# A change to a kernel

A Trainium2 kernel in raw Bass. Each change is traced through the code before it is run; then its result is given, and at the end why.

## The inputs

From the reference program:

~~~python
D_MODEL = 1024
BATCH = 1
SEQ = 512
DEPTH = 2
D_MLSTM = D_MODEL
N_MLSTM_HEADS = 4
MLSTM_HEAD_DIM = D_MLSTM // N_MLSTM_HEADS
D_CONV = D_MODEL
N_CONV_GROUPS = 8
D_MIX = D_MLSTM + D_CONV
D_IN_PROJ = 2 * D_MLSTM + 2 * D_CONV
MLSTM_CONV_K = 4
CONFORMER_CONV_K = 31
CHUNK = 128
D_FF = 4 * D_MODEL
N_ADA = 6
EPS = 1e-6
DEPTH_2 = 1
HEAD_DIM = 64
A_HEADS = 8
A_KV_HEADS = 2
IDX_HEADS = 8
IDX_DIM = 64
TOPK_MAX = 256
B_HEADS = 8
B_KV_HEADS = 2
WINDOW = 128
Q_BLOCK = 128
D_FF_2 = 4 * D_MODEL
ROPE_THETA = 10000.0
RMS_EPS = 1e-6
LN_EPS = 1e-6
A_Q = A_HEADS * HEAD_DIM
A_KV = A_KV_HEADS * HEAD_DIM
IDX_Q = IDX_HEADS * IDX_DIM
B_Q = B_HEADS * HEAD_DIM
B_KV = B_KV_HEADS * HEAD_DIM
SPLIT_SIZES = (A_Q, A_KV, A_KV, IDX_Q, IDX_DIM, IDX_HEADS, B_Q, B_KV, B_KV, D_MODEL, D_MODEL)
D_IN = sum(SPLIT_SIZES)
_drawn_inputs = setup_inputs
def setup_inputs(seed=0):
    out = dict(first_inputs(seed))
    for name, value in second_inputs(seed + 1).items():
        if name != "x":
            out[name + "_2"] = value
    return out
def setup_inputs(seed=0):
    import zlib
    import numpy as np
    out = dict(_drawn_inputs(seed))
    spreads = {}
    factors = {'b_conv_m': 4.332,
     'g_mh': 3.299,
     'b_dw': 3.629,
     'b_cn': 6.398,
     'attn_norm_w_2': 5.682,
     'idx_k_norm_w_2': 8.0,
     'idx_k_norm_b_2': 8.0,
     'sinks_2': 33.28,
     'mlp_norm_w_2': 3.331,
     'final_norm_w_2': 8.011}
    for name, (base, spread) in spreads.items():
        noise = np.random.default_rng([zlib.crc32(name.encode()), seed]).standard_normal(out[name].shape)
        drawn = base * np.exp(spread * noise) if base else spread * noise
        out[name] = __import__('jax').numpy.asarray(drawn.astype(out[name].dtype))
    for name, factor in factors.items():
        out[name] = (out[name] * factor).astype(out[name].dtype)
    return out
~~~

## The kernel

This version passes the check below. Parts that the changes do not touch are left out, as marked.

~~~python
from contextlib import ExitStack
import numpy as np
import concourse.bass as bass
from concourse import mybir
ALU = mybir.AluOpType
ACT = mybir.ActivationFunctionType
F32 = mybir.dt.float32
F32R = mybir.dt.float32r
P = 128
T = 512
D = 1024
NT = D // P
LAYERS = 2
HEADS = 4
# ... lines 15 to 20 stand in the diff
CHAINED = 6
SHARED = 6
SHARES = NT - SHARED
TAP_TILE = 2
TAPS = (CONV_C - 1) * SHARES
TAPS_FROM = 11
RING = 4
KC = 4
# ... lines 29 to 36 left out
FF_TILES = 16
LAYER_TILES = O_FF + FF * FF_TILES
ADA_FIRST, ADA_GLU, ADA_UNITS, ADA_GROUP = 4, 8, 12, 3
FIRST_UNITS = (0, 2, 1, 3)
V_BADA, V_GPREM, V_GPOSTM, V_GPREF, V_GPOSTF, V_BCM, V_GMH, V_BDW, V_GCN, V_BCN = 0, 48, 56, 64, 72, 80, 88, 96, 104, 112
V_WCM, V_WDW = 128, 160
PARAM_DMAS = 15
class Signal:
    def __init__(self, sem, layer=0, group=0):
        self.sem, self.layer, self.group = sem, layer, group
# ... lines 47 to 58 left out
        self.eng, self.sem, self.n, self.loops, self.began = eng, sem, 0, [], []
    def did(self, instruction):
        instruction.then_inc(self.sem, 1)
        self.n += 1
        return self.n
    def wait(self, n=None):
        v = self.n if n is None else n
        for register, per in self.loops:
            v = register * per + v
        self.eng.wait_ge(self.sem, v)
# ... lines 69 to 72 left out
        _, per = self.loops.pop()
# ... lines 74 to 80 left out
        rows, columns = at
# ... lines 82 to 95 left out
    def chunk(self, tiles, finished=()):
        for at, n in finished:
# ... lines 98 to 125 left out
def o_head(h, e):
    return O_HEAD + 4 * h + e
# ... lines 128 to 165 left out
P_SCORES, P_GATE = 6, 9
# ... lines 167 to 204 left out
def program(nc, w, out):
    ctx = ExitStack()
    with ctx:
        def sb(name, shape, dt=F32):
            return ctx.enter_context(nc.sbuf_tensor(name, shape, dt))
        def ps(name):
            return ctx.enter_context(nc.psum_tensor(name, [P, T], F32))
        def sem(name):
            return ctx.enter_context(nc.semaphore(name))
        SLOT = NT * T
        HEAD_ROOM, ROWS_ROOM = 256, 248
        AROW, XROW = T + CONV_C - 1, T + CONV_M - 1
        SA, SB_, SC, SD = 0, SLOT, 2 * SLOT, 3 * SLOT
        SE = SD + NT * AROW
        SF = SE + NT * XROW + ROWS_ROOM
        SG, SH = SF + SLOT, SF + 2 * SLOT
# ... lines 221 to 227 left out
        region_f, region_r = Region(slots_f, starts), Region(slots_r, starts)
        def tile(slot, t, n=T):
            return region_f[:, slot + t * T:slot + t * T + n]
# ... lines 231 to 234 left out
        ring_low = sb("ring_low", [P, RING, KC, CW], F32R)
        ring_high = sb("ring_high", [P, RING, KC, CW], F32R)
        X = sb("X", [P, NT, T])
        ident = sb("ident", [P, P])
        ones = sb("ones", [P, P])
        upper = sb("upper", [P, P])
        param_cols = [sb(f"cols{l}", [P, T]) for l in range(LAYERS)]
        root = sb("root", [P, P])
# ... lines 243 to 248 stand in the diff
        ada_acc = sb("ada_acc", [P, T])
        scale = sb("scale", [P, 4 * NT])
        shift = sb("shift", [P, 2 * NT])
        cact = sb("cact", [P, NT])
        small = sb("small", [P, 64])
        ident_sums = sb("ident_sums", [P, 2 * HEADS])
        one_gain = sb("one_gain", [P, 2, 2, 2])
        zero = small[:, 0:1]
        bgate = small[0:8, 1:2]
        bgate_all = small[:, 1:2]
        eps_col = small[:, 2:3]
# ... lines 260 to 267 stand in the diff
        gate_pick = ident_sums[:]
        PB = [ps(f"product{i}") for i in range(4)]
        PM = [ps(f"side{i}") for i in range(4)]
        rb = PM[2][:]
        rb_out = PM[1][:]
        x_rows = region_f[:, SA:SA + BLK * D].rearrange("p (s d) -> p s d", s=BLK)
# ... lines 274 to 276 left out
        def gated(t, a=0, n=AROW):
            return region_f[:, SD + t * AROW + a:SD + t * AROW + a + n]
        def xm(t, a=0, n=XROW):
            return region_f[:, SE + t * XROW + a:SE + t * XROW + a + n]
        rows = [region_f[:, at:at + T].rearrange("p (r c) -> p r c", r=4) for at in (SH, SC + 7 * T)]
        def ada_raw(slot, b):
            return region_f[:, slot + b * 4 * T:slot + (b + 1) * 4 * T].rearrange("p (k c) -> p k c", k=4)
        FIRST_RAW = [SG, SC, SD, SE, SG, SF, SG, SF]
        vtok = region_f[:, SF:SF + BLK * D].rearrange("p (s c) -> p s c", s=BLK)
        first_rows = [ada_acc[:], sqt[:, 0, :]]
# ... lines 287 to 294 stand in the diff
        prob = region_f[:, SB_ + 4 * T:SB_ + 8 * T].rearrange("p (j c) -> p j c", j=BLK)
        wexp = [tile(SB_, j) for j in range(BLK)]
        dg = [prob[:, 3, 0:P], prob[:, 3, P:2 * P], prob[:, 3, 2 * P:3 * P], prob[:, 2, 0:P]]
        tap = [sqt[:, 0, :], sqt[:, 1, :], va[:, 0, :], va[:, 1, :]]
# ... lines 299 to 333 left out
        per = LAYER_CHUNKS // RING
# ... lines 335 to 338 left out
        head_done = Signal(sem("head_product_done"), 3 * HEADS)
        taken = [Signal(sem(f"product_taken{b}"), LAYER_TILES // 4, FF_TILES // 4) for b in range(4)]
# ... lines 341 to 378 left out
        gates_biased = Signal(sem("gates_biased"), 1)
# ... lines 380 to 402 stand in the diff
        r_small = Signal(sem("token_rstd_ready"))
        croot_ready = Signal(sem("group_root_ready"), 1)
        crn_small = Signal(sem("group_token_rstd"), 1)
        hroot_ready = Signal(sem("head_root_ready"), 1)
        hrn_small = Signal(sem("head_token_rstd"), 1)
        hrn_ready = Signal(sem("head_rstd_spread"), HEADS)
        sqn_ready = Signal(sem("head_squares"), 8)
        hm_var = Signal(sem("head_variance_done"), HEADS)
        hy_ready = Signal(sem("head_out_ready"), 8)
        hyh_ready = Signal(sem("head_out_high"), 8)
# ... lines 413 to 415 left out
        tap_ready = Signal(sem("tap_product_ready"), TAPS)
        tap_used = Signal(sem("tap_product_added"), TAPS)
# ... lines 418 to 468 left out
        pool_sem = sem("gpsimd_steps")
# ... lines 470 to 482 left out
        def head_square(t):
            return tile(SH, t)
        def prob_sum(hd):
            return tile(SA, 6 + hd % 2)
# ... lines 487 to 496 left out
        def wait(eng, place, signal, n):
            eng.wait_ge(signal.sem, place.value(signal, n))
# ... lines 499 to 507 left out
        def wait_taken(eng, place, o):
            wait(eng, place, taken[o % 4], o // 4 + 2)
        def wait_bank(eng, place, o):
            wait(eng, place, taken[o % 4], o // 4 + 1)
        def bank(o):
            return PB[o % 4]
        block = ctx.enter_context(nc.Block())
        @block.sync
        def _(sp):
# ... lines 517 to 582 left out
            for l in range(LAYERS):
# ... lines 584 to 627 left out
                for p in range(4):
                    load_pair(LAYER, I_OUT + 8 + 2 * p, w_out, 0, p * CW)
                    if l == 0:
                        if p == 0:
                            wait(sp, place, head_done, 3 * HEADS)
# ... lines 633 to 683 left out
        def _(pool):
            pool.memset(ones[:], 1.0).then_inc(pool_sem, 1)
            pool.memset(ident[:], 0.0).then_inc(pool_sem, 1)
# ... lines 687 to 693 stand in the diff
            pool.memset(one_col, 1.0).then_inc(pool_sem, 1)
            pool.affine_select(out=ident[:], in_=ident[:], compare_op=ALU.not_equal, fill=1.0, base=0,
# ... lines 696 to 702 stand in the diff
            pool.sem_inc(ada_summed.sem, 1)
            for b in range(4):
                pool.sem_inc(taken[b].sem, 1)
# ... lines 706 to 724 left out
            class Taps:
                def __init__(self):
                    self.added = 0
                def add(self, place, n):
                    for u in range(self.added, min(self.added + n, TAPS)):
# ... lines 730 to 732 left out
                        else:
                            wait(pool, place, tap_used, u + 1 - SHARES)
                        wait(pool, place, tap_ready, u + 1)
                        pool.tensor_tensor(tile(SC, t), tile(SC, t), tap[u % 4], ALU.add).then_inc(tap_used.sem, 1)
                    self.added = min(self.added + n, TAPS)
            for l in range(LAYERS):
# ... lines 739 to 748 left out
                def add_probs(hd):
                    for j in range(1, BLK):
                        wait(pool, place, p_ready, 4 * hd + j + 1)
                        if j == 1 and hd >= 2:
                            wait(pool, place, head_done, 3 * hd - 3)
# ... lines 754 to 758 left out
                for hd in range(HEADS):
                    add_probs(hd)
                    low_part(place, LAYER, I_OUT + AHEAD + hd)
                    wait(pool, place, sqn_ready, 2 * hd + 2)
                    pool.tensor_tensor(head_square(2 * hd), head_square(2 * hd), head_square(2 * hd + 1),
# ... lines 764 to 766 left out
                    if i >= I_FF - 4:
                        sum_outputs(place, 0, i - (I_FF - 5))
# ... lines 769 to 775 stand in the diff
                        low_part(Place(l, g), LAYER, i)
                for i in range(I_FF + AHEAD, I_FF + FF_CHUNKS):
# ... lines 778 to 782 left out
                for i in range(AHEAD):
# ... lines 784 to 790 stand in the diff
                               pattern=[[1, P]], channel_multiplier=-1).then_inc(masks_ready.sem, 1)
# ... lines 792 to 797 left out
        def _(act):
            steps = Steps(act, act_sem)
            def high_part(place, plan, i):
# ... lines 801 to 805 left out
                act.activation(whole(ring_high[:, s, :, :], n), whole(ring_f[:, s, :, :], n),
                               ACT.Copy).then_inc(high_ready.sem, 1)
# ... lines 808 to 822 left out
            def deviation(place, sums, n, signal, at=0):
                act.activation(root[:, at:at + sums.shape[1]], sums, ACT.Sqrt, bias=eps_col,
                               scale=1.0 / n).then_inc(signal.sem, 1)
            def output_stats(place, b, slot, gain, ready, weights):
                for t in range(NT):
# ... lines 828 to 830 left out
                    act.activation(out_square(b, t), tile(slot, t), ACT.Square).then_inc(y_sq.sem, 1)
                    if t < CHAINED:
                        act.activation(gained_square(b, t), tile(slot, t), ACT.Square, scale=gain(t)).then_inc(yg_sq.sem, 1)
# ... lines 834 to 876 left out
            class Taps:
                def __init__(self):
                    self.made = 0
                def first(self, place):
                    for t in range(TAP_TILE, TAP_TILE + SHARES):
                        wait_taken(act, place, o_glua(t))
                        act.activation(tile(SC, t), gated(t, 0, T), ACT.Identity, bias=cols[:, V_BDW + t:V_BDW + t + 1],
                                       scale=cols[:, V_WDW + t:V_WDW + t + 1]).then_inc(tap_first.sem, 1)
                def make(self, place, n):
                    for u in range(self.made, min(self.made + n, TAPS)):
# ... lines 887 to 889 left out
                        at = V_WDW + k * NT + t
                        act.activation(tap[u % 4], gated(t, k, T), ACT.Identity,
                                       scale=cols[:, at:at + 1]).then_inc(tap_ready.sem, 1)
# ... lines 893 to 908 left out
            for l in range(LAYERS):
                place = Place(l)
                cols = param_cols[l]
# ... lines 912 to 959 left out
                for hd in range(HEADS):
                    taps.make(place, 1)
                    for t in (2 * hd, 2 * hd + 1):
# ... lines 963 to 968 left out
                        act.activation(xm(t, CONV_M - 1, T), bank(o)[:], ACT.Copy).then_inc(taken[o % 4].sem, 1)
                    for t in (2 * hd, 2 * hd + 1):
                        wait(act, place, xc_ready, t + 1)
                        act.activation(tile_r(SG, t), tile(SF, t), ACT.Copy).then_inc(xch_ready.sem, 1)
                for t in range(NT):
# ... lines 974 to 976 left out
                    act.activation(tile(SH, t), bank(o)[:], ACT.Copy).then_inc(taken[o % 4].sem, 1)
                    if t % 2:
                        taps.make(place, 1)
                for hd in range(HEADS):
                    ahead.of(place, I_K + hd // 2)
                    wait_done(act, place, LAYER, O_K + 2 * hd + 1)
                    for t in (2 * hd, 2 * hd + 1):
                        o = O_K + t
                        act.activation(tile(SG, t), bank(o)[:], ACT.Copy).then_inc(taken[o % 4].sem, 1)
                    taps.make(place, 2)
                for j in range(8):
# ... lines 988 to 991 left out
                    for half, signal in ((0, vhalf_ready), (1, taken[o % 4])):
                        hd = 2 * (j % 2) + half
                        at = j // 2 * HEADS + hd
                        act.activation(vtok[:, j // 2, hd * 2 * P:(hd + 1) * 2 * P], bank(o)[:, half * 2 * P:(half + 1) * 2 * P],
                                       ACT.Copy, accum_out=v_sums[:, at:at + 1]).then_inc(signal.sem, 1)
# ... lines 997 to 1003 left out
                steps.did(act.activation(gu, gu, ACT.Exp, scale=-1.0))
                steps.wait()
                act.activation(gu, gu, ACT.Ln, bias=one_col[0:HEADS]).then_inc(lsig_ready.sem, 1)
                def conv_square(t):
                    wait(act, place, cxc_ready, t + 1)
                    act.activation(tile(SD, t), tile(SC, t), ACT.Square).then_inc(csq_ready.sem, 1)
                for t in range(NT):
                    o = O_Z + t
                    ahead.of(place, I_Z + t)
# ... lines 1013 to 1019 stand in the diff
                        for u in {3: range(0, 4), 5: (4, 5)}[t]:
                            conv_square(u)
                taps.make(place, TAPS)
                conv_square(6)
                conv_square(7)
                def decay(h, j):
                    a_col = a_cols[:, j * HEADS + h:j * HEADS + h + 1]
                    if h:
                        wait(act, place, p_ready, 4 * (h - 1) + j + 1)
                    if j == 0:
                        wait(act, place, dg_ready, 4 * h + BLK)
                    if j < BLK - 1:
                        steps.did(act.activation(wexp[j][:, P:T - j * P], PM[0][:, (j + 1) * P:T],
# ... lines 1033 to 1042 stand in the diff
                    act.activation(tile(SA, t), bank(o)[:], ACT.Copy).then_inc(taken[o % 4].sem, 1)
# ... lines 1044 to 1053 stand in the diff
                wait(act, place, cvar, 2)
                deviation(place, PM[2][:, 0:P], P, croot_ready)
                for t in range(NT):
                    wait(act, place, cy_ready, t + 1)
                    act.activation(tile(SC, t), tile(SC, t), ACT.Silu, scale=cols[:, V_GCN + t:V_GCN + t + 1],
# ... lines 1059 to 1086 stand in the diff
                def head_out_high(t):
                    wait(act, place, hy_ready, t + 1)
                    act.activation(tile_r(SF, t), va[:, t % 2, :], ACT.Copy).then_inc(hyh_ready.sem, 1)
# ... lines 1090 to 1107 left out
            def swap(src, dst, signal, quadrants=4):
                for q in range(quadrants):
                    p0, p1 = q * 32, (q ^ 1) * 32
                    act.activation(dst[p0:p0 + 32, :], src[p1:p1 + 32, :], ACT.Copy).then_inc(signal.sem, 1)
# ... lines 1112 to 1122 left out
            act.activation(ik_raw, bank(U_IK)[0:IK, :], ACT.Copy).then_inc(taken[U_IK % 4].sem, 1)
# ... lines 1124 to 1126 left out
            act.activation(ik_tmp, ik_c, ACT.Square).then_inc(ik_squared.sem, 1)
# ... lines 1128 to 1132 left out
            act.activation(ik_rstd, ik_rstd, ACT.Exp, scale=-0.5).then_inc(ik_rstd_ready.sem, 1)
# ... lines 1134 to 1136 left out
            def token_values(k, o):
                ahead.of(place, CHUNK_OF[PAIR_OF[o]])
                wait_done(act, place, SECOND, o)
                act.activation(relu_s[k], bank(o)[:], ACT.Copy).then_inc(taken[o % 4].sem, 1)
            def values_out(k):
                act.wait_ge(vt_done.sem, k + 1)
                act.activation(VT[k], PM[3][:], ACT.Copy).then_inc(vt_ready.sem, 1)
# ... lines 1144 to 1250 left out
            def square_sums(k, s, part, signal):
                at = s % 2 * D // 2 if part.shape[1] < D else 0
# ... lines 1253 to 1258 left out
            def last_rows(ready, weights):
# ... lines 1260 to 1270 left out
                for s in range(BLK):
                    act.activation(out_rows[:, s, 0:T], out_rows[:, s, 0:T], ACT.Identity,
                                   scale=final_inv[:, s:s + 1]).then_inc(out_ready[0].sem, 1)
            mlp_group(Place(LAYERS, FF - 1), SECOND, Ahead(SECOND, J_FF + EARLY), J_FF, U_FF, last_rows, J_FF + FF_CHUNKS)
        @block.vector
        def _(dve):
# ... lines 1277 to 1311 left out
            def inverse_root(v, q, r, y, signal):
                steps.did(dve.reciprocal(y, r))
                steps.wait()
                steps.did(dve.tensor_tensor(q, v, y, ALU.mult))
                steps.wait()
                steps.did(dve.scalar_tensor_tensor(q, q, -0.5, y, ALU.mult, ALU.mult))
                steps.wait()
                dve.scalar_tensor_tensor(y, q, 1.5, y, ALU.add, ALU.mult).then_inc(signal.sem, 1)
            def refine(sums, n, count, signal, found=None):
                r, y = root[:, 0:count], inv_cols[:, 0:count]
                v, q = sums[:, 2 * P:2 * P + count], sums[:, 3 * P:3 * P + count]
                found = sums[:, 0:count] if found is None else found
                steps.did(dve.tensor_scalar(v, found, 1.0 / n, EPS, ALU.mult, ALU.add))
                inverse_root(v, q, r, y, signal)
# ... lines 1326 to 1369 left out
            def boundary(place, b, slot, n, gain, gain_next, move):
                sums, beside = PM[3], PB[2]
# ... lines 1372 to 1375 left out
                def scaled(t):
                    steps.did(dve.tensor_tensor(passing(t), tile(slot, t), rb_out, ALU.mult))
# ... lines 1378 to 1495 left out
            def take_params(place):
                wait(dve, place, cols_done, 1)
                steps.wait()
                src, cols = params_bank(place.layer), param_cols[place.layer]
# ... lines 1500 to 1509 left out
            for l in range(LAYERS):
                place = Place(l)
                md, cols = mod[l], param_cols[l]
# ... lines 1513 to 1564 left out
                def xm_low(*tiles):
                    for t in tiles:
                        o = O_XM + t
                        wait(dve, place, xmh_ready, t + 1)
                        dve.tensor_tensor(tile_r(SH, t), bank(o)[:], tile_r(SG, t).bitcast(F32),
                                          ALU.subtract).then_inc(taken[o % 4].sem, 1)
# ... lines 1571 to 1610 left out
                def bias_gates():
                    wait(dve, place, gates_done, 1)
                    wait(dve, place, vtr_done, 8)
                    dve.tensor_scalar(gate_parts, PM[0][:], bgate_all, None, ALU.add).then_inc(gates_biased.sem, 1)
                def gate_rows():
                    wait(dve, place, gates_biased, 1)
                    wait(dve, place, lsig_ready, 1)
                    steps.did(dve.scalar_tensor_tensor(glf, forget_gates, 0.0, gu, ALU.min, ALU.subtract))
                    steps.wait()
                    steps.did(dve.tensor_tensor_scan(gb, one_row, glf, 0.0, ALU.mult, ALU.add))
                    steps.wait()
                    wait(dve, place, ig_done, 1)
                    steps.did(dve.tensor_tensor(a_row, input_gates, gb, ALU.subtract))
# ... lines 1624 to 1630 stand in the diff
                        dve.scalar_tensor_tensor(tile(SC, t), PM[t % 2][:], -1.0 / P, tile(SC, t), ALU.mult,
                                                 ALU.add).then_inc(cxc_ready.sem, 1)
                def centre_values():
# ... lines 1634 to 1638 left out
                    for s in range(BLK):
                        for hd in range(HEADS):
                            at = s * HEADS + hd
                            v = vtok[:, s, hd * 2 * P:(hd + 1) * 2 * P]
                            dve.tensor_scalar(v, v, v_sums[:, at:at + 1], None, ALU.add).then_inc(vc_ready.sem, 1)
# ... lines 1644 to 1652 left out
                def diagonal(h):
                    wait(dve, place, bc_done, h + 1)
                    for j in range(BLK):
                        a_col = a_cols[:, j * HEADS + h:j * HEADS + h + 1]
                        dve.scalar_tensor_tensor(dg[j], PM[0][:, j * P:(j + 1) * P], a_col, upper[:],
                                                 ALU.add, ALU.add).then_inc(dg_ready.sem, 1)
                def weighted(h, j):
                    wait(dve, place, w_ready, 4 * h + j + 1)
                    wait(dve, place, qk_done, 4 * h + j + 1)
                    if h and j == 0:
# ... lines 1663 to 1686 stand in the diff
                        dve.tensor_tensor(tile(SC, t), tile(SC, t), PB[2 + t % 2][:], ALU.mult).then_inc(cy_ready.sem, 1)
                def conv_low(*tiles):
# ... lines 1689 to 1692 left out
                wait(dve, place, acol_ready, 1)
# ... lines 1694 to 1698 left out
                refine(PM[2], P, P, crn_small)
# ... lines 1700 to 1705 left out
                conv_normed(3)
                diagonal(1)
# ... lines 1708 to 1739 stand in the diff
                    dve.tensor_tensor(tile_r(SG, t), va[:, t % 2, :], tile_r(SF, t).bitcast(F32),
                                      ALU.subtract).then_inc(hys_ready.sem, 1)
                for t in range(NT):
                    if t >= 2:
                        wait(dve, place, hys_ready, t - 1)
                    dve.tensor_tensor(va[:, t % 2, :], tile(SG, t), PM[t // 2][:], ALU.mult).then_inc(hy_ready.sem, 1)
# ... lines 1746 to 1748 left out
                for t in range(NT):
# ... lines 1750 to 1760 left out
                    dve.tensor_tensor(tile(SA, t), bank(o)[:], tile(SA, t), ALU.add).then_inc(taken[o % 4].sem, 1)
# ... lines 1762 to 1782 left out
                def last_between(n):
                    if l == 0:
                        if n < ADA_GROUP:
                            at = g * (4 * ADA_GROUP) + 4 * n
# ... lines 1787 to 1907 left out
            def block_out(wd):
                par = wd % 2 * 8
                sums = stats[:, 16 + par:24 + par]
# ... lines 1911 to 2033 left out
        def _(pe):
# ... lines 2035 to 2059 left out
            def use_quad(place, plan, i, o, slots, need):
                for k in range(NT):
                    need(k)
                    for m in range(4):
                        c = i + 2 * (k // KC) + m // 2
                        s, kk, at = chunk_slot(c), k % KC, m % 2 * P
# ... lines 2066 to 2085 left out
            def spread(dst, columns):
                for s in range(BLK):
                    ins = pe.matmul(dst[:, s * P:(s + 1) * P], columns[:, s:s + 1].to_broadcast([P, P]), ident[:],
                                    start=True, stop=True)
                return ins
            def quarter_sums(dst, q, r, squares, start, stop):
                return pe.matmul(dst[32 * q:32 * q + 32, 0:P], one_hot[:, 7 - r:39 - r], squares, start=start, stop=stop)
            def quarter_spread(dst, q, r):
                rows_q = slice(32 * q, 32 * q + 32)
                return pe.matmul(dst, row_pick[rows_q, r:r + 1].to_broadcast([32, P]), inv_cols[rows_q, :],
                                 start=True, stop=True)
# ... lines 2097 to 2174 left out
            for l in range(LAYERS):
# ... lines 2176 to 2250 left out
                def conv_mean(t):
                    if TAP_TILE <= t < TAP_TILE + SHARES:
                        wait(pe, place, tap_used, TAPS - SHARES + t - TAP_TILE + 1)
                    else:
                        wait(pe, place, cv_ready, conv_count(t))
                    if t < 2:
                        wait(pe, place, acol_ready, 1)
                    else:
                        wait(pe, place, cxc_ready, t - 1)
                    pe.matmul(PM[t % 2][:], ones[:], tile(SC, t), start=True, stop=True).then_inc(cmean.sem, 1)
                def conv_vars(half):
# ... lines 2262 to 2264 left out
                    for s in range(BLK):
                        for q in range(4):
                            ins = quarter_sums(PM[2], q, BLK * half + s, tile(SD, BLK * half + q)[:, s * P:(s + 1) * P],
# ... lines 2268 to 2270 left out
                wait(pe, place, gates_biased, 1)
                pe.matmul(forget_gates, gate_pick[:, HEADS:2 * HEADS], gate_parts, start=True, stop=True).then_inc(fg_done.sem, 1)
# ... lines 2273 to 2284 stand in the diff
                conv_mean(1)
                gate_product(4)
# ... lines 2287 to 2296 left out
                def stabiliser(hd):
# ... lines 2298 to 2301 left out
                    pe.matmul(PM[0][:], neg_ident[:, hd:hd + 1].to_broadcast([HEADS, P]), max_row,
                              start=True, stop=True).then_inc(bc_done.sem, 1)
                def scores(hd, j):
                    u = 4 * hd + j
                    if u >= 2:
                        wait(pe, place, p_ready, u - 1)
                    else:
                        wait(pe, place, cxc_ready, NT)
                    for e in range(2):
# ... lines 2311 to 2329 stand in the diff
                        ins = pe.matmul(bank(o_head(hd, e))[:, j * P:T],
                                        vtok[:, j, (2 * hd + e) * P:(2 * hd + e + 1) * P],
                                        prob[:, j, j * P:T], start=j == 0, stop=j == BLK - 1)
                        if j == BLK - 1:
                            ins.then_inc(head_done.sem, 1)
# ... lines 2335 to 2356 left out
                wait_bank(pe, place, o_head(0, 0))
                wait_bank(pe, place, o_head(0, 1))
                weighted_values(0, 0)
                scores(0, 2)
                weighted_values(0, 1)
# ... lines 2362 to 2368 stand in the diff
                denominator(0)
# ... lines 2370 to 2374 left out
                for hd in range(1, HEADS):
                    for e in range(2):
                        wait_bank(pe, place, o_head(hd, e))
                    weighted_values(hd, 0)
                    scores(hd, 2)
                    weighted_values(hd, 1)
# ... lines 2381 to 2387 stand in the diff
                    if hd < HEADS - 1:
                        scores(hd + 1, 0)
                        scores(hd + 1, 1)
# ... lines 2391 to 2411 stand in the diff
                y = Need(lambda k: wait(pe, place, hys_ready, k + 1))
                for p in range(4):
                    use_half(place, LAYER, I_OUT + 8 + 2 * p, O_OUTH + 2 * p, (SF, SG), 0, y)
                    if l == 0 and p:
                        ada_columns(place, ADA_GLU + p - 1)
                    use_half(place, LAYER, I_OUT + 8 + 2 * p, O_OUTH + 2 * p, (SF, SG), 1, y,
# ... lines 2418 to 2432 left out
                if l == LAYERS - 1:
                    pe.wait_ge(params_2.sem, 16 * 5)
                    pe.transpose(PM[0][:, 0:2 * NT], rows_2, ident[0:2 * NT, 0:2 * NT])
                    pe.matmul(PM[0][:, 2 * NT:3 * NT], ones[0:1, :], sink_row, start=True, stop=True).then_inc(cols_2.sem, 1)
# ... lines 2437 to 2461 left out
            for p, (col, n) in enumerate(PROJ[:P_GATE]):
# ... lines 2463 to 2469 left out
                elif n == CW:
                    for kh in range(2):
                        turn = 4 * (p - P_SCORES) + 2 * kh
# ... lines 2473 to 2652 left out
~~~

## The check

Each version is built for the chip and then run in the instruction-level simulator with its race detector on. The run must end, and the outputs must be finite and agree with the reference within bounds. A version can fail by a data race, a semaphore race, a deadlock, NaN or inf, wrong values, a read of memory that it has not written, or a refusal by the build. The simulator fills memory that was never written with NaN and refuses most reads of bytes that still belong to an earlier tile.

## Change 1, to the kernel above

~~~diff
--- before.py
+++ after.py
@@ -15,6 +15,7 @@
 BLK = T // P
 FF = 4
 EPS = 1e-6
+MOST = 1e18
 DVE_GROUP = 21
 NEG = -1e30
 CONV_M, CONV_C = 4, 31
@@ -243,6 +244,7 @@
         inv_cols = sb("inv_cols", [P, P])
         one_hot = sb("one_hot", [P, 39])
         row_pick = sb("row_pick", [P, 8])
+        floor_rows = sb("floor_rows", [P, P])
         sqt = sb("sqt", [P, 2, T])
         va = sb("va", [P, 2, T])
         mod = [sb(f"mod{l}", [P, 48]) for l in range(LAYERS)]
@@ -260,8 +262,6 @@
         one_col = small[:, 3:4]
         idle = small[:, 4:5]
         a_cols = small[:, 8:24]
-        em_cols = small[:, 24:40]
-        am_cols = small[:, 8:40]
         v_sums = small[:, 40:56]
         x_sums = small[:, 56:60]
         neg_ident = small[0:HEADS, 60:64]
@@ -287,8 +287,8 @@
         def first_columns(k):
             return PM[1][:, 4 * k:4 * k + 4]
         max_row = ada_acc[0:HEADS, :]
-        m_row, a_row, gate_parts, gu, gb = (region_f[0:n, SE + k * T:SE + (k + 1) * T]
-                                             for k, n in ((2, HEADS), (3, HEADS), (4, P), (5, HEADS), (6, HEADS)))
+        a_row, gate_parts, gu, gb = (region_f[0:n, SE + k * T:SE + (k + 1) * T]
+                                     for k, n in ((3, HEADS), (4, P), (5, HEADS), (6, HEADS)))
         input_gates, forget_gates = PM[0][0:HEADS, :], PM[1][0:HEADS, :]
         glf = PM[1][0:HEADS, :]
         one_row = ones[0:HEADS, 0:1].to_broadcast([HEADS, T])
@@ -380,23 +380,18 @@
         fg_done = Signal(sem("forget_rows_done"), 1)
         ig_done = Signal(sem("input_rows_done"), 1)
         lsig_ready = Signal(sem("softplus_ready"), 1)
-        mrow_ready = Signal(sem("stabilizer_rows_ready"), 1)
+        mrow_ready = Signal(sem("stabilizer_rows_ready"), BLK)
         acol_done = Signal(sem("a_columns_done"), 1)
         acol_ready = Signal(sem("a_columns_ready"), 1)
         em_ready = Signal(sem("denominator_floor_ready"), 1)
-        hz_ready = Signal(sem("head_gated"), 8)
         vtr_done = Signal(sem("value_transposes_done"), 8)
         bc_done = Signal(sem("stabilizer_broadcast_done"), HEADS)
         dg_ready = Signal(sem("diagonal_exponent_ready"), 4 * HEADS)
         w_ready = Signal(sem("decay_weights_ready"), 4 * HEADS)
         qk_done = Signal(sem("qk_done"), 4 * HEADS)
         p_ready = Signal(sem("weighted_scores_ready"), 4 * HEADS)
-        floor_spread = Signal(sem("floor_spread"), HEADS)
-        floor_ready = Signal(sem("floor_ready"), HEADS)
-        floor_met = Signal(sem("negative_and_floor"), HEADS)
+        hvar_ready = Signal(sem("head_variance_and_floor"), 1)
         prob_added = Signal(sem("weighted_scores_added"), 3 * HEADS)
-        den_ready = Signal(sem("denominator_ready"), HEADS)
-        rden_ready = Signal(sem("denominator_inverse"), HEADS)
         vhalf_ready = Signal(sem("value_half_ready"), 8)
         vc_ready = Signal(sem("values_centred"), BLK * HEADS)
         root_ready = Signal(sem("root_ready"))
@@ -687,7 +682,8 @@
             pool.memset(upper[:], 0.0).then_inc(pool_sem, 1)
             pool.memset(small[:], 0.0).then_inc(pool_sem, 1)
             pool.memset(one_hot[:], 0.0).then_inc(pool_sem, 1)
-            pool.wait_ge(pool_sem, 5)
+            pool.memset(floor_rows[:], 0.0).then_inc(pool_sem, 1)
+            pool.wait_ge(pool_sem, 6)
             pool.memset(one_hot[:, 7:8], 1.0).then_inc(pool_sem, 1)
             pool.memset(one_gain[:], 1.0)
             pool.memset(eps_col, EPS).then_inc(pool_sem, 1)
@@ -696,7 +692,7 @@
                                pattern=[[-1, P]], channel_multiplier=1).then_inc(pool_sem, 1)
             pool.affine_select(out=upper[:], in_=upper[:], compare_op=ALU.is_ge, fill=NEG, base=0,
                                pattern=[[1, P]], channel_multiplier=-1).then_inc(pool_sem, 1)
-            pool.wait_ge(pool_sem, 10)
+            pool.wait_ge(pool_sem, 11)
             pool.sem_inc(consts.sem, 1)
             pool.sem_inc(done.sem, USED_FIRST)
             pool.sem_inc(ada_used.sem, 1)
@@ -769,7 +765,8 @@
                 sum_outputs(place, 0, 5)
                 for i in range(I_FF, I_FF + AHEAD):
                     low_part(place, LAYER, i)
-                wait(pool, place, hz_ready, NT)
+                for e in range(2):
+                    wait_taken(pool, place, o_head(HEADS - 1, e))
                 pool.memset(region_f[:, SE:SE + SLOT], 0.0).then_inc(y_cleared.sem, 1)
                 with pool.Fori(0, FF - 1) as g:
                     for i in range(I_FF + AHEAD, I_FF + AHEAD + FF_CHUNKS):
@@ -784,7 +781,7 @@
                     low_part(following, plan, i)
             place = Place(LAYERS)
             pool.memset(mask_pair, 0.0).then_inc(pool_sem, 1)
-            pool.wait_ge(pool_sem, 11)
+            pool.wait_ge(pool_sem, 12)
             pool.affine_select(out=mask_own, in_=mask_own, compare_op=ALU.is_ge, fill=NEG, base=0,
                                pattern=[[-1, P]], channel_multiplier=1).then_inc(masks_ready.sem, 1)
             pool.affine_select(out=mask_before, in_=mask_before, compare_op=ALU.is_ge, fill=NEG, base=-1,
@@ -1013,7 +1010,7 @@
                     wait_done(act, place, LAYER, o)
                     if t == 2:
                         wait(act, place, acol_done, 1)
-                        act.activation(am_cols, PM[1][:, 0:2 * BLK * HEADS], ACT.Copy).then_inc(acol_ready.sem, 1)
+                        act.activation(a_cols, PM[1][:, 0:BLK * HEADS], ACT.Copy).then_inc(acol_ready.sem, 1)
                     act.activation(tile(SE, t), bank(o)[:], ACT.Sigmoid).then_inc(taken[o % 4].sem, 1)
                     taps.make(place, 4)
                     if t in (3, 5):
@@ -1033,10 +1030,6 @@
                                                  ACT.Exp, bias=a_col))
                         steps.wait()
                     act.activation(wexp[j][:, 0:P], dg[j], ACT.Exp).then_inc(w_ready.sem, 1)
-                def floor_wide(h):
-                    wait(act, place, tap_used, TAPS)
-                    wait(act, place, floor_spread, h + 1)
-                    act.activation(tap[h], PM[1][:], ACT.Copy).then_inc(floor_ready.sem, 1)
                 def conv_share(t):
                     o = o_outa(t)
                     wait_done(act, place, LAYER, o)
@@ -1044,10 +1037,11 @@
                 def head_squares(h):
                     for e in range(2):
                         t = 2 * h + e
-                        wait_taken(act, place, o_head(h, e))
-                        act.activation(head_square(t), tile(SG, t), ACT.Square).then_inc(sqn_ready.sem, 1)
+                        wait(act, place, head_done, 3 * h + e + 1)
+                        act.activation(head_square(t), bank(o_head(h, e))[:], ACT.Square).then_inc(sqn_ready.sem, 1)
                 wait(act, place, acol_ready, 1)
-                act.activation(em_cols, em_cols, ACT.Exp, scale=-1.0).then_inc(em_ready.sem, 1)
+                wait(act, place, mrow_ready, BLK)
+                act.activation(floor_rows[:], floor_rows[:], ACT.Exp, scale=-1.0).then_inc(em_ready.sem, 1)
                 for j in range(BLK):
                     decay(0, j)
                 square_root_next()
@@ -1059,28 +1053,27 @@
                                    bias=cols[:, V_BCN + t:V_BCN + t + 1]).then_inc(ca_ready.sem, 1)
                     if t:
                         conv_high(place, t - 1)
-                    if t == 1:
-                        floor_wide(0)
+                    if t == 5:
+                        head_squares(0)
                 conv_high(place, NT - 1)
                 for h in range(HEADS):
                     ahead.of(place, I_OUT + h)
                     if h == 2:
                         conv_share(0)
                         conv_share(1)
-                    if h:
-                        floor_wide(h)
                     if h < HEADS - 1:
                         for j in range(BLK):
                             decay(h + 1, j)
-                        head_squares(h)
+                        if h:
+                            head_squares(h)
                 square_root_next()
                 conv_share(2)
                 conv_share(3)
                 ahead.of(place, I_OUT + 4)
                 head_squares(3)
                 ahead.of(place, I_OUT + 5)
-                wait(act, place, hm_var, HEADS)
-                deviation(place, PM[3][:, 0:P], 2 * P, hroot_ready)
+                wait(act, place, hvar_ready, 1)
+                act.activation(root[:], PM[3][:, 2 * P:3 * P], ACT.Sqrt).then_inc(hroot_ready.sem, 1)
                 conv_share(4)
                 conv_share(5)
                 ahead.of(place, I_OUT + 6)
@@ -1624,7 +1617,10 @@
                     steps.wait()
                     steps.did(dve.tensor_tensor_scan(max_row, a_row, a_row, 0.0, ALU.max, ALU.max))
                     steps.wait()
-                    dve.tensor_tensor(m_row, gb, max_row, ALU.add).then_inc(mrow_ready.sem, 1)
+                    for s in range(BLK):
+                        block_s = slice(s * P, (s + 1) * P)
+                        dve.tensor_tensor(floor_rows[32 * s:32 * s + HEADS, :], gb[:, block_s], max_row[:, block_s],
+                                          ALU.add).then_inc(mrow_ready.sem, 1)
                 def centre_conv(*tiles):
                     for t in tiles:
                         wait(dve, place, cmean, t + 1)
@@ -1663,24 +1659,25 @@
                         wait(dve, place, head_done, 3 * h)
                     dve.scalar_tensor_tensor(prob[:, j, j * P:T], score_bank(h, j)[:, 0:T - j * P], 1.0 / 16,
                                              wexp[j][:, 0:T - j * P], ALU.mult, ALU.mult).then_inc(p_ready.sem, 1)
-                def floored(h):
-                    wait(dve, place, head_done, 3 * h + 3)
-                    wait(dve, place, floor_ready, h + 1)
-                    dve.scalar_tensor_tensor(tap[h], PM[1][:], -1.0, tap[h], ALU.mult, ALU.max).then_inc(floor_met.sem, 1)
-                    wait(dve, place, floor_met, h + 1)
-                    dve.tensor_tensor(tap[h], PM[1][:], tap[h], ALU.max).then_inc(den_ready.sem, 1)
-                def scaled(h):
-                    wait(dve, place, den_ready, h + 1)
-                    dve.reciprocal(tap[h], tap[h]).then_inc(rden_ready.sem, 1)
-                    wait(dve, place, rden_ready, h + 1)
-                    for e in range(2):
-                        o = o_head(h, e)
-                        dve.tensor_tensor(tile(SG, 2 * h + e), bank(o)[:], tap[h], ALU.mult).then_inc(taken[o % 4].sem, 1)
                 def head_gate(h):
                     for t in (2 * h, 2 * h + 1):
+                        o = o_head(h, t % 2)
                         wait(dve, place, sqn_ready, t + 1)
-                        dve.scalar_tensor_tensor(tile(SG, t), tile(SG, t), cols[:, V_GMH + t:V_GMH + t + 1],
-                                                 tile(SE, t), ALU.mult, ALU.mult).then_inc(hz_ready.sem, 1)
+                        dve.scalar_tensor_tensor(tile(SG, t), bank(o)[:], cols[:, V_GMH + t:V_GMH + t + 1],
+                                                 tile(SE, t), ALU.mult, ALU.mult).then_inc(taken[o % 4].sem, 1)
+                def floor_squares():
+                    wait(dve, place, head_done, 3 * HEADS)
+                    wait(dve, place, em_ready, 1)
+                    met, found = floor_rows[:], PM[1][:, 0:P]
+                    steps.did(dve.scalar_tensor_tensor(met, found, -1.0, met, ALU.mult, ALU.max))
+                    steps.wait()
+                    steps.did(dve.tensor_tensor(met, found, met, ALU.max))
+                    steps.wait()
+                    steps.did(dve.tensor_scalar(met, met, MOST, EPS ** 0.5, ALU.min, ALU.mult))
+                    steps.wait()
+                    steps.did(dve.tensor_tensor(met, met, met, ALU.mult))
+                    steps.wait()
+                    return met
                 def conv_normed(*tiles):
                     for t in tiles:
                         wait(dve, place, crn_ready, t + 1)
@@ -1708,32 +1705,33 @@
                 conv_low(1)
                 conv_normed(4)
                 conv_low(2)
-                floored(0)
                 conv_normed(5)
                 conv_low(3)
                 conv_normed(6, 7)
                 conv_low(4, 5)
-                scaled(0)
                 weighted(1, 0)
                 weighted(1, 1)
                 conv_low(6, 7)
+                head_gate(0)
                 for h in range(1, HEADS):
                     weighted(h, 2)
                     weighted(h, 3)
                     if h < HEADS - 1:
                         diagonal(h + 1)
-                    floored(h)
                     if h < HEADS - 1:
                         weighted(h + 1, 0)
                         weighted(h + 1, 1)
-                    scaled(h)
-                    head_gate(h - 1)
-                head_gate(3)
+                    head_gate(h)
+                met = floor_squares()
+                wait(dve, place, hm_var, HEADS)
+                v, q = (PM[3][:, k * P:(k + 1) * P] for k in (2, 3))
+                dve.scalar_tensor_tensor(v, PM[3][:, 0:P], 1.0 / (2 * P), met, ALU.mult, ALU.add).then_inc(hvar_ready.sem, 1)
                 wait(dve, place, hroot_ready, 1)
                 settled(dve)
                 wait(dve, place, crn_ready, NT)
-                refine(PM[3], 2 * P, P, hrn_small)
-                wait(dve, place, hz_ready, NT)
+                inverse_root(v, q, root[:], inv_cols[:], hrn_small)
+                for e in range(2):
+                    wait_taken(dve, place, o_head(HEADS - 1, e))
                 wait(dve, place, hrn_ready, HEADS)
                 def head_low(t):
                     wait(dve, place, hyh_ready, t + 1)
@@ -2273,12 +2271,11 @@
                 pe.matmul(input_gates, gate_pick[:, 0:HEADS], gate_parts, start=True, stop=True).then_inc(ig_done.sem, 1)
                 gate_product(1)
                 gate_product(2)
-                wait(pe, place, mrow_ready, 1)
+                wait(pe, place, mrow_ready, BLK)
                 settled(pe)
                 for s in range(BLK):
-                    for n, row in enumerate((a_row, m_row)):
-                        at = (n * BLK + s) * HEADS
-                        ins = pe.transpose(PM[1][:, at:at + HEADS], row[:, s * P:(s + 1) * P], ident[0:HEADS, 0:HEADS])
+                    ins = pe.transpose(PM[1][:, s * HEADS:(s + 1) * HEADS], a_row[:, s * P:(s + 1) * P],
+                                       ident[0:HEADS, 0:HEADS])
                 ins.then_inc(acol_done.sem, 1)
                 gate_product(3)
                 conv_mean(0)
@@ -2311,19 +2308,13 @@
                         ins = pe.matmul(score_bank(hd, j)[:, 0:T - j * P], tile(SG, 2 * hd + e)[:, j * P:(j + 1) * P],
                                         tile(SH, 2 * hd + e)[:, j * P:T], start=e == 0, stop=e == 1)
                     ins.then_inc(qk_done.sem, 1)
-                def floor_columns(hd):
-                    if hd:
-                        wait(pe, place, den_ready, hd)
-                    else:
-                        wait(pe, place, em_ready, 1)
-                        wait(pe, place, p_ready, 3)
-                    floors = em_cols.rearrange("p (s h) -> p s h", h=HEADS)[:, :, hd]
-                    spread(PM[1], floors).then_inc(floor_spread.sem, 1)
                 def denominator(hd):
-                    wait(pe, place, floor_ready, hd + 1)
-                    pe.matmul(PM[1][:, 0:P], ones[:], prob[:, 0, 0:P], start=True, stop=True)
+                    wait(pe, place, p_ready, 4 * hd + BLK)
                     wait(pe, place, prob_added, 3 * hd + 3)
-                    pe.matmul(PM[1][:, P:T], ones[:], prob_sum(hd)[:, P:T], start=True, stop=True).then_inc(head_done.sem, 1)
+                    for s in range(BLK):
+                        sums = prob[:, 0, 0:P] if s == 0 else prob_sum(hd)[:, s * P:(s + 1) * P]
+                        ins = quarter_sums(PM[1], s, hd, sums, hd == 0, hd == HEADS - 1)
+                    ins.then_inc(head_done.sem, 1)
                 def weighted_values(hd, j):
                     wait(pe, place, p_ready, 4 * hd + j + 1)
                     for e in range(2):
@@ -2362,7 +2353,6 @@
                 scores(0, 3)
                 conv_spreads(0)
                 stabiliser(1)
-                floor_columns(0)
                 weighted_values(0, 2)
                 conv_spreads(2)
                 weighted_values(0, 3)
@@ -2381,7 +2371,6 @@
                     scores(hd, 3)
                     if hd < HEADS - 1:
                         stabiliser(hd + 1)
-                    floor_columns(hd)
                     weighted_values(hd, 2)
                     weighted_values(hd, 3)
                     denominator(hd)
@@ -2391,21 +2380,20 @@
                     conv_product(hd)
                 def head_vars(*heads):
                     wait(pe, place, pair_sums, heads[-1] + 1)
-                    for s in range(BLK):
-                        for hd in heads:
-                            ins = quarter_sums(PM[3], hd, s, head_square(2 * hd)[:, s * P:(s + 1) * P], s == 0, s == BLK - 1)
-                            if s == BLK - 1:
-                                ins.then_inc(hm_var.sem, 1)
+                    for hd in heads:
+                        for s in range(BLK):
+                            ins = quarter_sums(PM[3], s, hd, head_square(2 * hd)[:, s * P:(s + 1) * P], hd == 0, hd == HEADS - 1)
+                        ins.then_inc(hm_var.sem, 1)
                 head_vars(0, 1, 2)
                 conv_product(4)
                 head_vars(3)
                 conv_product(5)
                 wait(pe, place, hrn_small, 1)
-                wait(pe, place, den_ready, HEADS)
-                for s in range(BLK):
-                    for hd in range(HEADS):
-                        ins = quarter_spread(PM[hd][:, s * P:(s + 1) * P], hd, s)
-                        if s == BLK - 1:
+                for turn in range(HEADS):
+                    for s in range(BLK):
+                        hd = (s + turn) % HEADS
+                        ins = quarter_spread(PM[hd][:, s * P:(s + 1) * P], s, hd)
+                        if turn == HEADS - 1:
                             ins.then_inc(hrn_ready.sem, 1)
                 conv_product(6)
                 conv_product(7)
~~~

### Trace

1. Hunks in order.
   - `MOST = 1e18` is new, as is SBUF `floor_rows` [128,128], 512 B per partition.
   - `em_cols`, `am_cols` and `m_row` go.
   - `mrow_ready` becomes 4 per layer. Floor, denominator and `hz_ready` signals go; `hvar_ready` arrives.
   - Pool gets one more memset, with counts 6, 11 and 12. Its `hz_ready` wait becomes two `wait_taken`.
   - ACT copies only `a_cols`, exponentiates `floor_rows`, squares from the head's bank, and takes a plain Sqrt of `PM[3]`.
   - DVE writes `floor_rows`, gates straight from the bank, and gets `floor_squares` and a new variance.
   - PE transposes only `a_row`, accumulates denominators in `PM[1]` quadrants, and swaps quadrant and row in `head_vars` and the spreads.

2. Is the algebra equal? Before, y = num/den was normalised by sqrt(mean(y²)+EPS). Multiplying through by den gives num / sqrt(mean(num²) + EPS·den²). `met` is max(-found, floor), then max(found, met), clamped at 1e18, times `EPS ** 0.5`, squared: EPS·den², at most 1e30. `v` is `PM[3]/(2P) + met`. `inverse_root` computes 1/r, then one Newton step on v. The EPS bias is rightly absent from the new Sqrt.

3. Pool counts. Counted memsets are ones, ident, upper, small, one_hot and floor_rows: 6. Then one_hot column, `eps_col`, `one_col` and two selects give 11. `mask_pair` gives 12. All three constants agree.

4. Which rows of `floor_rows` hold what? DVE writes partitions 32s..32s+3 for s = 0..3; the memset leaves 0 elsewhere, and exp(-0) = 1. `quarter_sums` writes 32 partitions through `one_hot[:, 7 - r:39 - r]`, so idle rows of `found` are 0. Idle `met` becomes 1, then 1e-6. In layer 1 these rows start at 1e-6, and exp gives about 1 again. No idle root is zero, and nothing is unwritten.

5. Operand rules for the new row write: both inputs, `gb` and `max_row`, start at partition 0, so they share a quadrant; only the output moves to quadrant s. The Trainium skill's Vector page asks for equal start quadrants of two SBUF inputs and treats a different output quadrant merely as a held start. In `floor_squares` and the variance op exactly one tensor comes from PSUM, within that memory's limit of one.

6. Who orders `floor_rows`? Four increments of `mrow_ready`; ACT waits for BLK before the in-place Exp; DVE waits `em_ready`. Each dependent DVE op has `steps.did` and `steps.wait`. The last read of `met` increments `hvar_ready`, ACT follows, and DVE waits `hroot_ready`. `gb` sits at SE+6T and is overwritten by ACT's sigmoid at t=6; PE waits for BLK before transposing and ACT waits `acol_done` at t=2, so all four reads of `gb` are finished.

7. Does `PM[1]` survive accumulation over heads? For head 0 each quadrant s gets start=True; heads 1 and 2 add; head 3 stops. `first_mm` clears only its own quadrant of the bank. Earlier uses include the transposes and odd `conv_mean`; scores wait `cxc_ready` NT, and `p_ready` 4 follows. Between heads the printed PE code uses `PM[0]` for the stabiliser. `score_bank` is not printed. The before version filled `PM[1]` with floors and sums between the heads' scores, so from head 1 on a score bank there would already have clashed with them. DVE reads after `head_done` 12, and PE next writes `PM[1]` after `hrn_small`.

8. Bank release now depends on squares: can the chain lock? ACT at t=5 waits `head_done` 1 and 2, which PE gives in `weighted_values(0, 3)`. DVE's head 0 weighting came before the old `floored(0)`, thus before `conv_normed(5)`. `conv_low(4, 5)` needs a later ACT step, but PE's head 0 does not need it. Then `weighted(1, 0)` needs `decay(1, 0)`, `scores(1, 0)` and `head_done` 3, none of which needs head 0's bank released. `head_gate(0)` sees `sqn_ready` 1 and 2, and PE's `wait_bank` for head 1 opens.

9. Middle trip, h=1. ACT does `decay(2, 0..3)` with `p_ready` up to 8, then `head_squares(1)` at `head_done` 4 and 5. DVE gives `p_ready` 7 and 8 before `weighted(2, 0)`. Pool adds head 1's probabilities after `sqn_ready` 2; `prob_added` 6 lets PE finish denominator 1 and score head 2. `head_gate(1)` waits `sqn_ready` 3 and 4 and frees head 2's banks. Last, h=3: `head_squares(3)` waits 10 and 11; Pool forms the fourth pair; `head_vars(3)` runs. Ring and `stabiliser` wait lines are left out; no printed line closes a cycle.

10. Write-after-read. Squares overwrite SH, read by that head's scores, issued before its last weighted values; matmuls complete in order, so `head_done` covers them. Gating overwrites SG, with the same order behind `sqn_ready`. ACT and DVE read one bank in turn through `sqn_ready`, and only DVE increments `taken`. Pool clears SE after `wait_taken` for both banks of head 3; earlier `head_gate` reads are older on that DVE queue. Removing `floor_wide` removes writes to `tap`; `va` is next written after `cxc_ready`, which follows `tap_used` through `conv_mean`.

11. `PM[3]`: heads 0 to 3 accumulate row hd of quadrant s; `hm_var` reaches 4 on the last one. DVE puts v in columns 256..383, ACT reads after `hvar_ready`, DVE resumes after `hroot_ready`, and PE overwrites only after `hrn_small`, the last op of `inverse_root`. `inv_cols` is protected by `crn_ready` NT.

12. The spread: row tile s now writes bank hd, so one bank receives four row tiles. The PSUM page warns that different row tiles must not write a bank and quadrant at once. Issue order is turn 0: (0,0),(1,1),(2,2),(3,3); turn 1: (0,1),(1,2),(2,3),(3,0); the last begins (0,3). Neighbours never share a bank. Yet (1,1) and (0,1), three issues apart, use different rows; in-order completion alone does not forbid a small overlap. Row tile 0 must first finish (0,0), issued one place before (1,1), so little overlap is left. Nothing printed closes it fully. The last turn's four increments reach HEADS.

13. Correction to step 10: heads' banks being DVE-only rests on unit numbering partly left out; the per-unit `taken` count and the unchanged unit order carry it.

14. Weighing: algebra, counts, rows and waits hold. The riskiest access is the spread across row tiles; the line `hd = (s + turn) % HEADS` keeps the four concurrent tiles in four banks, leaving only a possible narrow overlap. The forecast is a pass, with a PSUM conflict as the main alternative.

Verdict before the run: it passes the check (chance of passing: 70 in 100).

### Result

The version failed with a data race.

~~~text
PsumBankConflict: PSUM bank conflict (core 0): PE WRITE(side1) and the earlier PE WRITE(side1) both use PSUM bank 5, partitions 0-31, and nothing orders them: the earlier instruction is PE instruction #1400 and engine PE is only synchronized with PE instructions through #1374. PSUM collision: two Tensor Engine matmuls from different row tiles (stationary operands at SBUF partitions 32 and 0, tiling mode 32x128) write the same PSUM bank quadrant (partitions 0-127 and 0-127) without ordering. The PE array runs different row tiles of one tiling mode concurrently; on trn2 this is NRT error 1004 (PSUM_COLLISION) at 4 or more fp32 columns per matmul and silently wrong sums at 1-2 columns.
Prior Instruction I-10603 :  PE Matmult out=[dt.float32@side1_set+128:[[512, 128], [1, 128]]] in=[dt.float32@inv_cols_set+4096:[[128, 32], [1, 128]], dt.float32@row_pick_set+257:[[8, 32], [0, 128]]] start_tensor_calc=True stop_tensor_calc=True tile_size=(32, 128) tile_position=(32, 0) 
Current Instruction I-10606 :  PE Matmult out=[dt.float32@side1_set:[[512, 128], [1, 128]]] in=[dt.float32@inv_cols_set:[[128, 32], [1, 128]], dt.float32@row_pick_set+1:[[8, 32], [0, 128]]] start_tensor_calc=True stop_tensor_calc=True tile_size=(32, 128) tile_position=(0, 0) 
~~~

## Trying a fix

Step 12 found it: the message's stationary operands start at partitions 32 (earlier, `side1_set+128`, pair (1,1)) and 0 (current, `side1_set`, pair (0,1)), both writing `PM[1]`, unordered. Each spread must contract all 128 rows, so that one row tile fills every bank.

~~~diff
--- before.py
+++ after.py
@@ -2393,5 +2393,7 @@
                     for s in range(BLK):
                         hd = (s + turn) % HEADS
-                        ins = quarter_spread(PM[hd][:, s * P:(s + 1) * P], s, hd)
+                        at = 32 * s + hd
+                        ins = pe.matmul(PM[hd][:, s * P:(s + 1) * P], ident[:, at:at + 1].to_broadcast([P, P]), inv_cols[:],
+                                        start=True, stop=True)
                         if turn == HEADS - 1:
                             ins.then_inc(hrn_ready.sem, 1)
~~~

Column 32s+hd of `ident` picks that row of `inv_cols`, and at most column 99 is used. Every spread spans all row groups, so queue order suffices. Idle rows enter times zero and are finite, about 1000. The counts of `hrn_ready` stay. What remains is a fault later in the layer, or wrong values from the new floor arithmetic, which the race hid; both look less likely than a pass. Chance of passing: 84 in 100.

The patched version passed the check.

The run confirms that the race is gone and nothing behind it fails; it was not run on a chip. The patch cures the fault: every spread now uses one full-height row tile. It gives up the overlap of four row tiles, and the rotation by `turn` no longer serves a purpose. "Each spread must contract all 128 rows" is too strong: completion waits between turns would also order the writes. No other printed place needs mending.

## Why change 1 failed

The rule stands in the message and in the Trainium skill's PSUM page: different row tiles must not write one bank and quadrant at once, and software must synchronise them. Writing different columns of that bank does not help. Before the change the call was `quarter_spread(PM[hd][:, s * P:(s + 1) * P], hd, s)`, so each bank had one row tile. Each matmul here writes 128 columns, so a chip is exposed to error 1004; this pair was not run on one.

The trace in hindsight. Step 12 went wrong. It found the very pair, (1,1) and (0,1), and said "Nothing printed closes it fully", yet let it go with "little overlap is left"; step 14 forecast a pass. Distance in issue order was weighed as if it were synchronisation. "Row tile 0 must first finish (0,0)" is supported by nothing printed, and even if it held it would order row tile 0 only with itself and say nothing about (1,1). Completion in program order does not keep two writes apart in time. The printed loop, with no wait between turns, already decided the case.

Step 14's phrase "the four concurrent tiles in four banks" holds within a turn only; the boundary between turns breaks it.

No second fault showed: the patched version keeps everything else in the change.

To carry over. When a change swaps which index picks the row tile and which picks the PSUM bank, list the row tiles that write each bank and quadrant. If one of these gets more than one row tile of one tiling mode, put a completion wait or an explicit drain between their writes, or give all its writes the same row tile, as the patch does. Rotating the issue order is neither.
